# A change to a kernel

A Trainium2 kernel in Tile for eight cores. Each change is traced through the code before it is run; then its result is given, and at the end why.

## The inputs

From the reference program:

~~~python
D_MODEL = 2048
BATCH = 1
SEQ = 256
DEPTH = 2
N_MIXERS = 2
N_HEADS = 16
HEAD_DIM = D_MODEL // N_HEADS
Q_BLOCK = 128
CONV_WIDTH = 3
D_FF = 4 * D_MODEL
N_MOD = 6
RMS_EPS = 1e-6
FORGET_BIAS_CENTER = 3.0
kernel_name = 'fox_shortconv_hybrid_adaln'
_drawn_inputs = setup_float32
def setup_float32(seed: int = 0) -> dict:
    key = jax.random.key(0)
    ks = jax.random.split(key, 16)
    D = D_MODEL
    n_fox = (DEPTH + 1) // 2
    n_conv = DEPTH // 2
    nrm = lambda k, shape, fan_in, mult=1.0: jax.random.normal(k, shape, jnp.float32) * (mult * fan_in ** -0.5)
    return {
        'x': jax.random.normal(ks[0], (BATCH, SEQ, D), jnp.float32),
        'c': jax.random.normal(ks[1], (BATCH, D), jnp.float32),
        'ada_w': nrm(ks[2], (DEPTH, D, N_MOD * D), D, 0.5),
        'ada_b': 0.01 * jax.random.normal(ks[3], (DEPTH, N_MOD * D), jnp.float32),
        'norm_mix': 1.0 + 0.02 * jax.random.normal(ks[4], (DEPTH, D), jnp.float32),
        'norm_mlp': 1.0 + 0.02 * jax.random.normal(ks[5], (DEPTH, D), jnp.float32),
        'fox_w_in': nrm(ks[6], (n_fox, D, 3 * D + N_HEADS), D),
        'fox_b_f': FORGET_BIAS_CENTER + 0.1 * jax.random.normal(ks[7], (n_fox, N_HEADS), jnp.float32),
        'fox_w_out': nrm(ks[8], (n_fox, D, D), D),
        'conv_w_in': nrm(ks[9], (n_conv, D, 3 * D), D),
        'conv_w': nrm(ks[10], (n_conv, CONV_WIDTH, D), CONV_WIDTH),
        'conv_w_out': nrm(ks[11], (n_conv, D, D), D),
        'mlp_w_up': nrm(ks[12], (DEPTH, D, D_FF), D),
        'mlp_w_down': nrm(ks[13], (DEPTH, D_FF, D), D_FF),
        'final_norm': 1.0 + 0.02 * jax.random.normal(ks[14], (D,), jnp.float32),
    }
def setup_float32(seed=0):
    import zlib
    import numpy as np
    out = dict(_drawn_inputs(seed))
    spreads = {}
    factors = {'norm_mix': 4.547, 'norm_mlp': 4.27, 'fox_b_f': 64.0, 'final_norm': 7.657}
    for name, (base, spread) in spreads.items():
        noise = np.random.default_rng([zlib.crc32(name.encode()), seed]).standard_normal(out[name].shape)
        drawn = base * np.exp(spread * noise) if base else spread * noise
        out[name] = __import__('jax').numpy.asarray(drawn.astype(out[name].dtype))
    for name, factor in factors.items():
        out[name] = (out[name] * factor).astype(out[name].dtype)
    return out
def setup_inputs():
    return {k: jnp.asarray(v).astype(jnp.bfloat16) for k, v in setup_float32(0).items()}
~~~

## The kernel

This version passes the check below.

~~~python
from concourse import mybir
import concourse.bass as bass
from concourse.masks import make_identity
from concourse.libnrt import PhysicalAddress, logical_to_physical_core_id, get_dma_mask_from_physical
BF = mybir.dt.bfloat16
HF = mybir.dt.float16
F32 = mybir.dt.float32
U16 = mybir.dt.uint16
ALU = mybir.AluOpType
ACT = mybir.ActivationFunctionType
AX = mybir.AxisListType
GROUPS = [list(range(8))]
D = 2048
TH = 128
NH = 2
EPS = 1e-6
NEG = -1e30
RING = 16
DEPTH_Q = 4
FU = False
F0B = False
F1B = False
F2B = False
FY = False
def input_shard_spec():
    eight = ("core_a", "core_b", "hbm")
    return {
        "norm_mix": (None, eight),
        "norm_mlp": (None, eight),
        "final_norm": (eight,),
        "conv_w": (None, None, eight),
        "fox_w_out": (None, None, eight),
        "conv_w_out": (None, None, eight),
        "mlp_w_up": (None, None, eight),
        "mlp_w_down": (None, eight, None),
    }
class K:
    pass
def fused_send(tc, cc, sem, src_of, dst_of, then=None):
    same = True
    for arm in tc.SwitchCoreId([mybir.EngineType.Pool], n=256):
        me = arm.logical % 8
        base = arm.logical - me
        phys = [logical_to_physical_core_id(base + r, arm.node_id_4, trn_type="TRN2") for r in range(8)]
        mask = min(get_dma_mask_from_physical(arm.pa.phys, p) for p in phys)
        pas = [PhysicalAddress.from_phys(p) for p in phys]
        dst = [bass.Dst(dst_of(me), rid=pas[r].rid, pnc=pas[r].pnc, write_sem=sem.sem) for r in range(8)]
        if same:
            tr = [bass.RemoteDMATransfer(dma_engine_mask=mask, srcs=[src_of(0)], dsts=dst)]
        else:
            tr = [bass.RemoteDMATransfer(dma_engine_mask=mask, srcs=[src_of(r)], dsts=[dst[r]]) for r in range(8)]
        cc.remote_dma_fused(tr)
        if then is not None:
            then()
    return 64
def kernel(tc, ins, outs):
    nc = tc.nc
    out = outs[0]
    nc.scalar.preload_act_table_set("natural_log_exp_and_others")
    from contextlib import ExitStack
    with ExitStack() as es:
        cst = es.enter_context(tc.sbuf_pool(name="cst", bufs=1))
        ring = es.enter_context(tc.sbuf_pool(name="ring", bufs=RING))
        wk = es.enter_context(tc.sbuf_pool(name="wk", bufs=2))
        gp = es.enter_context(tc.sbuf_pool(name="gp", bufs=2))
        pmm = es.enter_context(tc.psum_pool(name="pmm", bufs=4))
        psm = es.enter_context(tc.psum_pool(name="psm", bufs=2))
        pat = es.enter_context(tc.psum_pool(name="pat", bufs=2))
        es.enter_context(tc.manual_schedule(engines={mybir.EngineType.PE, mybir.EngineType.DVE, mybir.EngineType.Activation}))
        def cols(ap2d, off, n):
            return ap2d[:, off:off + n].rearrange("(k p) f -> p k f", p=128)
        def dyn(ap2d, base, n=256):
            return ap2d[:, bass.ds(pid * n + base, n)].rearrange("(k p) f -> p k f", p=128)
        def ada_src(l, c):
            return dyn(ins["ada_w"][l], c * D)
        def up_src(l, j):
            return cols(ins["mlp_w_up"][l], 256 * j, 256)
        def down_src(l, j):
            return ins["mlp_w_down"][l][:, 512 * j:512 * j + 512].rearrange("(k p) f -> p k f", p=128)
        fw = ins["fox_w_in"][0]
        cw = ins["conv_w_in"][0]
        def make_plan(pid):
            A = lambda l, c: (("ada", l, c), ada_src(l, c))
            U = lambda l, j: (("up", l, j), up_src(l, j))
            Dn = lambda l, j: (("down", l, j), down_src(l, j))
            C = lambda i: (("conv", i), dyn(cw, i * D))
            F = lambda i: (("fox", i), dyn(fw, i * D))
            plan = [A(0, 0), A(0, 1), F(0), F(1), F(2), A(0, 2), A(0, 3), (("fox_out",), cols(ins["fox_w_out"][0], 0, 256)), A(0, 4)]
            plan += [U(0, j) for j in range(4)] + [A(0, 5)] + [Dn(0, j) for j in range(4)]
            plan += [A(1, 1), A(1, 0), C(1), C(2), C(0), A(1, 2), (("conv_out",), cols(ins["conv_w_out"][0], 0, 256)), A(1, 4), A(1, 3), (("g1x",), None)]
            plan += [U(1, j) for j in range(4)] + [A(1, 5)] + [Dn(1, j) for j in range(4)]
            return plan
        PRE = ["xt", "xn", "xnT", "hT"]
        state = K()
        state.next = 0
        state.done = 0
        W = {}
        dmas = []
        def throttle(inst, depth=DEPTH_Q):
            if len(dmas) >= depth:
                tc.add_manual_dep(inst.ins, dmas[-depth].ins.name,
                                  mybir.DependencyInfo(mybir.DependencyClass.Sync, mybir.DependencyReason.DATA),
                                  reason="bounded DMA queue")
            dmas.append(inst)
        def load_next():
            key, src = plan[state.next]
            state.next += 1
            if src is None:
                W[key] = ring.tile([128, 16, TH + 4], BF, name="g1x", tag="w")
                return
            kt, n = src.shape[1], src.shape[2]
            t = ring.tile([128, kt, n], BF, name="w", tag="w")
            step = kt // 4
            for i in range(4):
                throttle(nc.sync.dma_start(out=t[:, i * step:(i + 1) * step, :], in_=src[:, i * step:(i + 1) * step, :]),
                         3 if key == ("up", 0, 1) else DEPTH_Q)
            W[key] = t
        def pump():
            while state.next < len(plan) and state.next + len(PRE) < state.done + RING:
                load_next()
        used = set()
        def finish(key):
            used.add(key)
            order = PRE + [k for k, _ in plan]
            while state.done < len(order) and order[state.done] in used:
                state.done += 1
            pump()
        vec = cst.tile([48, 128], BF, name="vec")
        nc.vector.memset(vec[:], 0.0)
        ident_f = cst.tile([128, 128], F32, name="ident_f")
        make_identity(nc, ident_f[:])
        ident = cst.tile([128, 128], BF, name="ident")
        nc.vector.tensor_copy(ident[:], ident_f[:])
        ident_h = cst.tile([128, 128], HF, name="ident_h")
        nc.vector.tensor_copy(ident_h[:], ident_f[:])
        gpid = nc.gpsimd.partition_id()
        vpid = nc.vector.partition_id()
        tpid = nc.tensor.partition_id()
        cvec = cst.tile([16, 128], BF, name="cvec")
        xt = ring.tile([128, NH, D], BF, name="xt", tag="w")
        xn_t = ring.tile([128, NH, D], HF, name="xn", tag="w")
        xnT = ring.tile([128, 16, 256], HF, name="xnT", tag="w")
        hT = ring.tile([128, 16, 256], HF, name="hT", tag="w")
        xin = ins["x"][0]
        am = cst.tile([128, 40], BF, name="am")
        ag0 = cst.tile([128, 8, 40], BF, name="ag0")
        nc.sync.dma_start(out=cvec[:], in_=ins["c"].rearrange("o (k p) -> (o k) p", p=128))
        throttle(nc.sync.dma_start(out=xt[:, 0, :], in_=xin[0:TH, :]))
        pid = nc.sync.partition_id()
        plan = make_plan(pid)
        load_next()
        load_next()
        for i in range(2):
            throttle(nc.sync.dma_start(out=xt[:, 1, 1024 * i:1024 * i + 1024], in_=xin[TH:2 * TH, 1024 * i:1024 * i + 1024]))
        nc.gpsimd.dma_start(out=vec[24:28, :], in_=ins["norm_mix"].rearrange("l (b p) -> (l b) p", p=128))
        nc.gpsimd.dma_start(out=vec[28:32, :], in_=ins["norm_mlp"].rearrange("l (b p) -> (l b) p", p=128))
        nc.gpsimd.dma_start(out=vec[32:34, :], in_=ins["final_norm"].rearrange("(b p) -> b p", p=128))
        nc.gpsimd.dma_start(out=vec[34:40, :], in_=ins["conv_w"][0].rearrange("t (b p) -> (t b) p", p=128))
        for l in range(2):
            nc.gpsimd.dma_start(
                out=vec[12 * l:12 + 12 * l, :],
                in_=ins["ada_b"][l].rearrange("(c f) -> c f", f=D)[:, bass.ds(gpid * 256, 256)].rearrange("c (b p) -> c b p", p=128))
        NMIX, NMLP, NFIN, CONVW = 24, 28, 32, 34
        bft = cst.tile([128, 2], BF, name="bft")
        nc.gpsimd.dma_start(out=am[:, 8:40].rearrange("p (b f) -> p b f", b=2),
                            in_=fw[bass.ds(gpid * 256, 256), 3 * D:3 * D + 16].rearrange("(b p) f -> p b f", p=128))
        nc.gpsimd.dma_start(out=bft[:], in_=ins["fox_b_f"][:, bass.ds(gpid * 2, 2)].to_broadcast([128, 2]))
        load_next()
        load_next()
        load_next()
        pump()
        ones_f = cst.tile([128, 128], F32, name="ones_f")
        nc.vector.memset(ones_f[:], 1.0)
        ones_b = cst.tile([128, 1], BF, name="ones_b")
        nc.vector.memset(ones_b[:], 1.0)
        eps_t = cst.tile([128, 1], F32, name="eps_t")
        nc.vector.memset(eps_t[:], EPS)
        u0 = cst.tile([128, 256], BF, name="u0")
        nc.gpsimd.memset(u0[:], -1.0)
        nc.gpsimd.affine_select(out=u0[:], in_=u0[:], compare_op=ALU.is_ge, fill=0.0, base=0,
                                pattern=[[1, 256]], channel_multiplier=-1)
        u1 = cst.tile([128, 256], BF, name="u1")
        nc.gpsimd.memset(u1[:], -1.0)
        nc.gpsimd.affine_select(out=u1[:], in_=u1[:], compare_op=ALU.is_ge, fill=0.0, base=-128,
                                pattern=[[1, 256]], channel_multiplier=-1)
        mask_f = cst.tile([128, 128], F32, name="mask_f")
        nc.gpsimd.memset(mask_f[:], 0.0)
        nc.gpsimd.affine_select(out=mask_f[:], in_=mask_f[:], compare_op=ALU.is_ge, fill=NEG, base=0,
                                pattern=[[-1, 128]], channel_multiplier=1)
        mask = cst.tile([128, 128], BF, name="mask")
        nc.gpsimd.tensor_copy(mask[:], mask_f[:])
        cu = cst.tile([128, 2, 256 + 2], F32, name="cu")
        nc.gpsimd.memset(cu[:, :, 0:2], 0.0)
        cact = cst.tile([128, 16], HF, name="cact")
        def activate_c():
            pc = psm.tile([128, 16], BF, name="pc", tag="ps")
            nc.tensor.transpose(pc[:], cvec[:], ident[0:16, 0:16])
            cT = cst.tile([128, 16], F32, name="cT")
            nc.vector.tensor_copy(cT[:], pc[:])
            csg = cst.tile([128, 16], F32, name="csg")
            nc.scalar.activation(csg[:], cT[:], ACT.Exp, scale=-1.0)
            nc.vector.tensor_scalar(csg[:], csg[:], 1.0, None, op0=ALU.add)
            nc.vector.reciprocal(csg[:], csg[:])
            nc.vector.tensor_mul(cact[:], csg[:], cT[:])
        vT = cst.tile([128, 48], F32, name="vT")
        def vectors():
            pv = psm.tile([128, 48], BF, name="pv", tag="ps")
            nc.tensor.transpose(pv[:], vec[:], ident[0:48, 0:48])
            nc.vector.tensor_copy(vT[:], pv[:])
        mods = {}
        def warm(n, pool=None, tag="ps"):
            ps = (pool or psm).tile([128, 128], F32, name="warm", tag=tag)
            for i in range(n):
                nc.tensor.matmul(ps[:], ident[:], ident[:], start=True, stop=True)
        def ada(l, c, row=None, out=None):
            w = W[("ada", l, c)]
            ps = pmm.tile([128, 2], F32, name="pada", tag="mm") if (l, c) == (1, 5) else psm.tile([128, 2], F32, name="pada", tag="ps")
            for b in range(2):
                for k in range(16):
                    nc.tensor.matmul(ps[:, b:b + 1], w[:, k, b * 128:(b + 1) * 128], cact[:, k:k + 1],
                                     start=(k == 0), stop=(k == 15))
            m = cst.tile([128, 2], F32, name="mod%d%d" % (l, c)) if out is None else out
            if row is None or out is None:
                bias = vT[:, 12 * l + 2 * c:12 * l + 2 * c + 2] if row is None else bp1[:, row - NMIX:row - NMIX + 2]
                nc.vector.tensor_add(m[:, 0:2], ps[:], bias)
            else:
                for b in range(2):
                    nc.vector.tensor_scalar(m[:, b:b + 1], ps[:, b:b + 1], vT[:, row + b:row + b + 1],
                                            gb[:, row - NMIX + b:row - NMIX + b + 1], op0=ALU.mult, op1=ALU.add)
            mods[l, c] = m
            finish(("ada", l, c))
            return m if row is None else (m, row)
        gb = cst.tile([128, 2], F32, name="gb")
        bp1 = cst.tile([128, 8], F32, name="bp1")
        def gain_bias():
            for i, (l, c) in enumerate(((0, 1), (1, 1), (0, 4), (1, 4))):
                o = 12 * l + 2 * c
                nc.vector.tensor_scalar(bp1[:, 2 * i:2 * i + 2], vT[:, o:o + 2], 1.0, None, op0=ALU.add)
            nc.vector.tensor_mul(gb[:], bp1[:, 0:2], vT[:, NMIX:NMIX + 2])
        def exchange(dst, src, pattern, kind, h, fused=False):
            with tc.collective(replica_groups=GROUPS, shared_outs=[dst], sems=1, stream="h%d" % h) as cc:
                (r,) = cc.sems
                if fused and kind == "repeat":
                    if kind == "repeat":
                        inc = fused_send(tc, cc, r, lambda q: src, lambda me: dst[:, me])
                    else:
                        inc = fused_send(tc, cc, r, lambda q: src[:, q, :], lambda me: dst[:, me, :])
                else:
                    inc = cc.remote_dma_broadcast_einops(dst, src, remote_sem=r, **{kind: pattern})
                cc.wait_inc(r, inc, acquire=[dst])
        xinv = {}
        def xstats(h, part=None):
            if part == 1:
                nc.vector.tensor_scalar(xn_t[:, h, :], xt[:, h, :], xinv[h][:], None, op0=ALU.mult)
                return
            ssq = wk.tile([128, 1], F32, name="ssq")
            junk = gp.tile([128, D], BF, name="junk", tag="dsend")
            nc.scalar.activation(junk[:], xt[:, h, :], ACT.Square, accum_out=ssq[:])
            lnv = wk.tile([128, 1], F32, name="lnv")
            nc.scalar.activation(lnv[:], ssq[:], ACT.Ln, bias=eps_t[:], scale=1.0 / D)
            inv = wk.tile([128, 1], F32, name="inv")
            nc.scalar.activation(inv[:], lnv[:], ACT.Exp, scale=-0.5)
            xinv[h] = inv
            if part is None:
                xstats(h, 1)
        def xtrans(h):
            for g in range(2):
                pt = pmm.tile([128, 8, 128], HF, name="pt", tag="mm")
                for k in range(8):
                    nc.tensor.transpose(pt[:, k, :], xn_t[:, h, (8 * g + k) * 128:(8 * g + k + 1) * 128], ident_h[:])
                eng = nc.vector.tensor_copy if g == 0 else nc.scalar.copy
                eng(xnT[:, 8 * g:8 * g + 8, h * TH:(h + 1) * TH], pt[:])
        def hmod(h):
            ts = slice(h * TH, (h + 1) * TH)
            for k in range(16):
                r, b = divmod(k, 2)
                sc, sh0 = ag0[:, r, 2 * b:2 * b + 2].bitcast(F32), ag0[:, r, 4 + 2 * b:6 + 2 * b].bitcast(F32)
                if k % 4 == 3:
                    nc.gpsimd.tensor_scalar(hT[:, k, ts], xnT[:, k, ts], sc, sh0, op0=ALU.mult, op1=ALU.add)
                elif k % 2 == 0:
                    nc.vector.tensor_scalar(hT[:, k, ts], xnT[:, k, ts], sc, sh0, op0=ALU.mult, op1=ALU.add)
                else:
                    nc.scalar.activation(hT[:, k, ts], xnT[:, k, ts], ACT.Identity, scale=sc, bias=sh0)
        xres = [None, None]
        def residual():
            pr = pmm.tile([128, 2, 256], BF, name="pr", tag="mm")
            for h in range(NH):
                for b in range(2):
                    nc.tensor.transpose(pr[:, b, h * TH:(h + 1) * TH], xt[:, h, bass.ds(tpid * 256 + b * 128, 128)], ident[:])
            for h in range(NH):
                xres[h] = cst.tile([128, 2, TH], F32, name="xres0_%d" % h)
                nc.vector.tensor_copy(xres[h][:], pr[:, :, h * TH:(h + 1) * TH])
        qT = cst.tile([128, 2, 256], HF, name="qT", tag="qT")
        kT = cst.tile([128, 2, 256], HF, name="kT", tag="kT")
        vv = cst.tile([128, NH, 256], HF, name="vv", tag="vv")
        lfb = cst.tile([128, NH, 2, 2, 128], BF, name="lfb")
        def proj_qk(i, h, between=None):
            ts = slice(h * TH, (h + 1) * TH)
            w = W[("fox", i)]
            ps = pmm.tile([128, 2, TH], F32, name="pqk", tag="mm")
            for b in range(2):
                for k in range(16):
                    nc.tensor.matmul(ps[:, b, :], w[:, k, b * 128:(b + 1) * 128], hT[:, k, ts], start=(k == 0), stop=(k == 15))
                if b == 0 and between is not None:
                    between()
            if i == 0:
                nc.scalar.mul(qT[:, :, ts], ps[:], float(128 ** -0.5))
            else:
                nc.vector.tensor_copy(kT[:, :, ts], ps[:])
            if h == 1:
                finish(("fox", i))
        def proj_v(h):
            ts = slice(h * TH, (h + 1) * TH)
            w = W[("fox", 2)]
            ps = pmm.tile([128, 256], F32, name="pvv", tag="mm")
            for k in range(16):
                nc.tensor.matmul(ps[:], hT[:, k, ts], w[:, k, :], start=(k == 0), stop=(k == 15))
            nc.scalar.copy(vv[:, h, :], ps[:])
            if h == 1:
                finish("hT")
                finish(("fox", 2))
        def forget(h):
            ts = slice(h * TH, (h + 1) * TH)
            ps = psm.tile([128, 16], F32, name="pfg", tag="ps")
            for k in range(16):
                nc.tensor.matmul(ps[:], hT[:, k, ts], ag0[:, k // 2, 8 + 16 * (k % 2):24 + 16 * (k % 2)], start=(k == 0), stop=(k == 15))
            z = wk.tile([128, 2], F32, name="z")
            nc.vector.tensor_add(z[:], ps[:, bass.ds(vpid * 2, 2)], bft[:])
            az = wk.tile([128, 2], F32, name="az")
            nc.scalar.activation(az[:], z[:], ACT.Abs)
            nc.scalar.activation(az[:], az[:], ACT.Exp, scale=-1.0)
            nc.scalar.activation(az[:], az[:], ACT.Ln, bias=1.0)
            lf = wk.tile([128, 2], F32, name="lf")
            nc.vector.scalar_tensor_tensor(lf[:], z[:], 0.0, az[:], op0=ALU.min, op1=ALU.subtract)
            lw = lf[:].rearrange("p (b o) -> p b o", o=1).to_broadcast([128, 2, 128])
            nc.vector.tensor_copy(lfb[:, h, 0], lw)
            nc.vector.tensor_sub(lfb[:, h, 1], lw, lfb[:, h, 0])
        pn_, sc_ = {}, {}
        def scores(h):
            nk = (h + 1) * TH
            ts = slice(h * TH, (h + 1) * TH)
            sc_[h] = []
            for hd in range(2):
                s = pat.tile([128, 256], F32, name="psc", tag="pa")
                sc_[h].append(s)
                for e in range(2):
                    nc.tensor.matmul(s[:, 0:nk], lfb[:, 0, e, hd, :], u0[:, 0:nk], start=(e == 0), stop=False)
                    if h == 1:
                        nc.tensor.matmul(s[:, 0:nk], lfb[:, 1, e, hd, :], u1[:, 0:nk], start=False, stop=False)
                nc.tensor.matmul(s[:, ts], ident[:], mask[:], start=False, stop=False)
                nc.tensor.matmul(s[:, 0:nk], qT[:, hd, ts], kT[:, hd, 0:nk], start=False, stop=True)
        def softmax(h):
            nk = (h + 1) * TH
            mx = wk.tile([128, 2], F32, name="mx")
            pexp = wk.tile([128, 2, 256], HF, name="pexp")
            sm = wk.tile([128, 2], F32, name="sm")
            pn = wk.tile([128, 2, 256], HF, name="pn")
            for hd in range(2):
                s = sc_[h][hd]
                nc.vector.reduce_max(mx[:, hd:hd + 1], s[:, 0:nk], axis=AX.X)
                nc.vector.tensor_scalar(mx[:, hd:hd + 1], mx[:, hd:hd + 1], -1.0, None, op0=ALU.mult)
                nc.scalar.activation(pexp[:, hd, 0:nk], s[:, 0:nk], ACT.Exp, bias=mx[:, hd:hd + 1],
                                     accum_out=sm[:, hd:hd + 1])
            for hd in range(2):
                nc.vector.reciprocal(sm[:, hd:hd + 1], sm[:, hd:hd + 1])
                nc.vector.tensor_scalar(pn[:, hd, 0:nk], pexp[:, hd, 0:nk], sm[:, hd:hd + 1], None, op0=ALU.mult)
            pn_[h] = pn
        pTs_ = {}
        def ptrans(h):
            pn = pn_[h]
            pT = pat.tile([128, 2, 2, 128], HF, name="pTp", tag="pa")
            pTs = wk.tile([128, 2, 2, 128], HF, name="pTs")
            for hd in range(2):
                for kb in range(h + 1):
                    nc.tensor.transpose(pT[:, hd, kb, :], pn[:, hd, kb * TH:(kb + 1) * TH], ident_h[:])
            nc.vector.tensor_copy(pTs[:, :, 0:h + 1, :], pT[:, :, 0:h + 1, :])
            pTs_[h] = pTs
        def pv(h):
            pTs = pTs_[h]
            po = pat.tile([128, 2, TH], F32, name="po", tag="pa")
            for hd in range(2):
                for kb in range(h + 1):
                    nc.tensor.matmul(po[:, hd, :], vv[:, kb, hd * 128:(hd + 1) * 128], pTs[:, hd, kb, :],
                                     start=(kb == 0), stop=(kb == h))
            o = gp.tile([128, 2, TH], HF, name="osend", tag="osend")
            nc.vector.tensor_copy(o[:], po[:])
            return o
        sq_, ss_ = {}, {}
        def sumsq(h):
            ps = psm.tile([128, 1], F32, name="pss", tag="ps")
            for b in range(2):
                nc.tensor.matmul(ps[:], sq_[h][:, b, :], ones_b[:], start=(b == 0), stop=(b == 1))
            ss_[h] = ps
        msg_ = {}
        def mnew(h):
            msg_[h] = gp.tile([128, 2, TH + 4], BF, name="msg", tag="msg")
        def mshift(h, sh):
            nc.vector.tensor_copy(msg_[h][:, :, TH + 2:TH + 4], sh[:].rearrange("p (b o) -> p b o", o=1).to_broadcast([128, 2, 2]))
        def mscale(h, a, bs=(0, 1)):
            am_, row = a
            for b in bs:
                nc.vector.tensor_scalar(msg_[h][:, b, 2:TH + 2], xres[h][:, b, :], am_[:, b:b + 1], vT[:, row + b:row + b + 1],
                                        op0=ALU.mult, op1=ALU.mult)
        def residual_step(h, name, tag, gate, a, product):
            xn = cst.tile([128, 2, TH], F32, name=name, tag=tag)
            sq = wk.tile([128, 2, TH], BF, name="sq", tag="sq")
            old, xres[h], sq_[h] = xres[h], xn, sq
            for b in range(2):
                ps = pmm.tile([128, TH], F32, name="pres", tag="mm")
                product(b, ps)
                nc.vector.scalar_tensor_tensor(xn[:, b, :], ps[:], gate[:, b:b + 1], old[:, b, :], op0=ALU.mult, op1=ALU.add)
                nc.scalar.activation(sq[:, b, :], xn[:, b, :], ACT.Square)
                if a is not None:
                    mscale(h, a, (b,))
        def mfill(h):
            m = msg_[h]
            nc.vector.tensor_copy(m[:, :, 0:2].bitcast(F32), ss_[h][:].rearrange("p (b o) -> p b o", o=1).to_broadcast([128, 2, 1]))
            return m[:]
        def msend(h, fused=False):
            m = mfill(h)
            g = gp.tile([128, 16, TH + 4], BF, name="g%d" % h, tag="g")
            exchange(g[:].bitcast(U16).rearrange("p (r b) t -> p r b t", b=2), m.bitcast(U16), "R p b t -> S p R b t", "repeat", h, fused)
            return g
        def msg_tiles():
            gs = [gp.tile([128, 16, TH + 4], BF, name="g%d" % h, tag="g") for h in range(NH)]
            return gs, [g[:].bitcast(U16).rearrange("p (r b) t -> p r b t", b=2) for g in gs]
        def msg_in(cc, sem, h, gu):
            return cc.remote_dma_broadcast_einops(gu[h], mfill(h).bitcast(U16), remote_sem=sem, repeat="R p b t -> S p R b t")
        def inv_of(ssum):
            lnv = wk.tile([128, 1], F32, name="lnv2")
            n = ssum.shape[0]
            nc.scalar.activation(lnv[0:n], ssum, ACT.Ln, bias=eps_t[0:n], scale=1.0 / D)
            inv = wk.tile([128, 1], F32, name="inv2", tag="inv3", bufs=3)
            nc.scalar.activation(inv[0:n], lnv[0:n], ACT.Exp, scale=-0.5)
            return inv
        def token_inv(g):
            ss = wk.tile([128, 1], F32, name="ss")
            part = g[:].rearrange("p (r b) t -> p r b t", b=2)[:, :, 0, 0:2].bitcast(F32)
            nc.vector.reduce_sum(ss[:], part, axis=AX.XY)
            return inv_of(ss[:])
        def diag_inv(g, mid=None):
            inv = token_inv(g)
            if mid is not None:
                mid()
            dg = wk.tile([128, 128], F32, name="dg")
            nc.vector.tensor_scalar(dg[:], ident_f[:], inv[:], None, op0=ALU.mult)
            return dg
        def inv_bcast(dg, pool=None, tag="ps"):
            ps = (pool or psm).tile([128, 128], F32, name="pib", tag=tag)
            nc.tensor.matmul(ps[:], ones_f[:], dg[:], start=True, stop=True)
            ib = wk.tile([128, 128], F32, name="ib")
            nc.scalar.copy(ib[:], ps[:])
            return ib
        def mixer_out(key, src, gate, h, l, a=None):
            w = W[key]
            def product(b, ps):
                for k in range(16):
                    nc.tensor.matmul(ps[:], w[:, k, b * 128:(b + 1) * 128], src[:, k // 2, k % 2, :], start=(k == 0), stop=(k == 15))
            residual_step(h, "xmid%d_%d" % (l, h), "xmid%d" % h, gate, a, product)
            if h == 1:
                finish(key)
        def proj_mm(key, g, last, between=None):
            w = W[key]
            ps = []
            for b in range(2):
                ps.append(pmm.tile([128, TH + 1], F32, name="pup", tag="mm"))
                for k in range(16):
                    nc.tensor.matmul(ps[b][:], w[:, k, b * 128:(b + 1) * 128], g[:, k, 2:TH + 3],
                                     start=(k == 0), stop=(k == 15))
                if b == 0 and between is not None:
                    between()
            if last:
                finish(key)
            return ps
        def times_inv(ps, ib, name, then):
            t = wk.tile([128, 2, TH], F32, name=name)
            for b in range(2):
                nc.vector.tensor_mul(t[:, b, :], ps[b][:, 0:TH], ib[:])
                then(b, t[:, b, :], ps[b][:, TH:TH + 1])
        def up_evac(ps, ib, u, j):
            t2 = wk.tile([128, 2, TH], F32, name="t2")
            times_inv(ps, ib, "t1", lambda b, t, c: nc.vector.tensor_scalar(t2[:, b, :], t, c, 0.0, op0=ALU.add, op1=ALU.max))
            nc.scalar.activation(u[:, 2 * j:2 * j + 2, :], t2[:], ACT.Square)
        def down(l, h, j, u, s, last, t0=0, tn=TH, gates=None):
            w = W[("down", l, j)]
            for q in range(2):
                k0 = 4 * j + 2 * q
                if gates is None:
                    ps = pmm.tile([128, 2, TH], F32, name="pdn", tag="mm")
                for b in range(2):
                    po = pmm.tile([128, TH], F32, name="pdg", tag="mm") if gates is not None else ps[:, b, :]
                    for k in range(8):
                        nc.tensor.matmul(po[:, 0:tn], w[:, k, (2 * q + b) * 128:(2 * q + b + 1) * 128], u[:, k, t0:t0 + tn],
                                         start=(k == 0), stop=(k == 7))
                    if gates is None:
                        continue
                    gt = gates[:, k0 + b:k0 + b + 1]
                    if b == 0:
                        nc.scalar.activation(s[:, k0 + b, 0:tn], po[:, 0:tn], ACT.Copy, scale=gt)
                    else:
                        nc.vector.tensor_scalar(s[:, k0 + b, 0:tn], po[:, 0:tn], gt, None, op0=ALU.mult)
                if gates is None:
                    (nc.scalar.copy, nc.vector.tensor_copy)[q](s[:, k0:k0 + 2, 0:tn], ps[:, :, 0:tn])
            if last:
                finish(("down", l, j))
        def dsend(s, h, fused):
            rg = gp.tile([128, 8, 256], BF, name="rg%d" % h, tag="ex", bufs=4)
            exchange(rg[:], s[:].rearrange("p (r b) t -> p r (b t)", b=2), "R p S f -> S p R f", "rearrange", h, fused)
            return rg
        def reduce(l, h, rg, gate, a=None):
            def product(b, ps):
                for r in range(8):
                    nc.tensor.matmul(ps[:], ident[:], rg[:, r, b * TH:(b + 1) * TH], start=(r == 0), stop=(r == 7))
            residual_step(h, "xend%d_%d" % (l, h), "xend%d" % h, gate, a, product)
        cst_ = {}
        def conv_c(h, ps, ib):
            z = wk.tile([128, 2, TH], F32, name="czc")
            times_inv(ps, ib, "t1", lambda b, t, c: nc.vector.tensor_scalar(z[:, b, :], t, c, None, op0=ALU.add))
            cst_["z"] = z
        def conv_u(h, ps, ib):
            z = cst_["z"]
            o0 = h * TH
            times_inv(ps, ib, "t1", lambda b, t, c: nc.vector.scalar_tensor_tensor(
                cu[:, b, 2 + o0:2 + o0 + TH], t, c, z[:, b, :], op0=ALU.add, op1=ALU.mult))
            cst_["acc"] = wk.tile([128, 2, TH], F32, name="acc")
        def conv_taps(h):
            o0 = h * TH
            acc = cst_["acc"]
            for b in range(2):
                nc.scalar.activation(acc[:, b, :], cu[:, b, o0:o0 + TH], ACT.Copy, scale=vT[:, CONVW + b:CONVW + 1 + b])
            for t_ in (1, 2):
                for b in range(2):
                    nc.vector.scalar_tensor_tensor(acc[:, b, :], cu[:, b, o0 + t_:o0 + t_ + TH],
                                                   vT[:, CONVW + 2 * t_ + b:CONVW + 2 * t_ + b + 1],
                                                   acc[:, b, :], op0=ALU.mult, op1=ALU.add)
        def conv_b(h, ps, ib):
            y = gp.tile([128, 2, TH], BF, name="ysend", tag="osend")
            acc = cst_["acc"]
            t = wk.tile([128, 2, TH], F32, name="t1")
            for b in range(2):
                nc.vector.tensor_mul(t[:, b, :], ps[b][:, 0:TH], ib[:])
            for b in range(2):
                nc.vector.scalar_tensor_tensor(y[:, b, :], t[:, b, :], ps[b][:, TH:TH + 1], acc[:, b, :], op0=ALU.add, op1=ALU.mult)
            return y
        def ysend(h, y, fused):
            yg = gp.tile([128, 8, 2, TH], BF, name="yg%d" % h, tag="ex", bufs=4)
            exchange(yg[:], y[:], "R p b t -> S p R b t", "repeat", h, fused)
            return yg
        frow = cst.tile([128, 256], F32, name="frow")
        def row_diag(v):
            dgs = []
            for b in range(2):
                dgs.append(wk.tile([128, 128], F32, name="dgr", tag="dg"))
                nc.vector.tensor_scalar(dgs[b][:], ident_f[:], v[:, b:b + 1], None, op0=ALU.mult)
            return dgs
        def row_of(dgs):
            ps = pmm.tile([128, 2, 128], F32, name="prow", tag="mm")
            for b in range(2):
                nc.tensor.matmul(ps[:, b, :], ones_f[:], dgs[b][:], start=True, stop=True)
            return ps
        hl_ = {}
        def split_x(h):
            t = cst.tile([128, 2, 2, TH], BF, name="hl%d" % h, tag=("qT", "kT")[h])
            nc.vector.tensor_copy(t[:, 0], xres[h][:])
            nc.vector.tensor_sub(t[:, 1], xres[h][:], t[:, 0])
            hl_[h] = t
        acc_ = {}
        def start_acc(i, h, t0, tn):
            pool, tag = ((pat, "pa"), (psm, "ps"), (pmm, "mm"))[i]
            acc_[i] = [pool.tile([128, 128], F32, name="plr%d" % i, tag=tag) for _ in range(2)]
            for b in range(2):
                for e in range(2):
                    nc.tensor.matmul(acc_[i][b][0:tn, :], hl_[h][:, e, b, t0:t0 + tn], ident[:], start=(e == 0), stop=False)
        def last_reduce(rg, i, tn, wait):
            pss = acc_[i]
            wait()
            m = gp.tile([128, 256], BF, name="fmsg", tag="fmsg", bufs=3)
            ss = wk.tile([128, 2], F32, name="fss", bufs=3)
            for b in range(2):
                ps = pss[b]
                for r in range(8):
                    nc.tensor.matmul(ps[0:tn, :], rg[:, r, b, :], ident[:], start=False, stop=(r == 7))
                sq = wk.tile([128, 128], BF, name="fsq", tag="sq")
                nc.scalar.activation(sq[0:tn], ps[0:tn], ACT.Square, accum_out=ss[0:tn, b:b + 1])
                nc.vector.tensor_mul(m[0:tn, 128 * b:128 * b + 128], ps[0:tn], frow[0:tn, 128 * b:128 * b + 128])
            return m, ss
        def final_inv(tn, sg):
            ss = wk.tile([128, 1], F32, name="ssf", bufs=3)
            nc.vector.reduce_sum(ss[0:tn], sg[0:tn], axis=AX.XY)
            return inv_of(ss[0:tn])
        def final(row0, tn, g, cuts, split, inv):
            ot = ring.tile([128, 8, 256], BF, name="ot", tag="w")
            for q, (r0, r1) in enumerate(cuts):
                if q == 0 or r1 < 8:
                    nc.vector.tensor_scalar(ot[0:tn, r0:r1], g[0:tn, r0:r1, 0:256], inv[0:tn], None, op0=ALU.mult)
                else:
                    nc.scalar.activation(ot[0:tn, r0:r1], g[0:tn, r0:r1, 0:256], ACT.Copy, scale=inv[0:tn])
            for r0, r1 in (cuts if split else ((0, 8),)):
                nc.sync.dma_start(out=out[0, row0:row0 + tn, 256 * r0:256 * r1],
                                  in_=ot[0:tn, r0:r1].rearrange("p r f -> p (r f)"))
        activate_c()
        xstats(0)
        xtrans(0)
        vectors()
        gain_bias()
        ada(0, 0, None, am[:, 4:8].bitcast(F32))
        ada(0, 1, NMIX, am[:, 0:4].bitcast(F32))
        exchange(ag0[:].bitcast(U16), am[:].bitcast(U16), "R p f -> S p R f", "repeat", 0)
        warm(28)
        xstats(1, 0)
        hmod(0)
        xstats(1, 1)
        def second_half():
            xtrans(1)
            finish("xn")
            hmod(1)
            finish("xnT")
        def pv0():
            o = pv(0)
            late.append(fused_send(tc, cc, sems[2], lambda q: o[:], lambda me: og0[:, me]))
        late = []
        gs, gu = msg_tiles()
        og0, og1 = [gp.tile([128, 8, 2, TH], HF, name="og%d" % h, tag="ex", bufs=4) for h in range(NH)]
        cc_es = ExitStack()
        cc = cc_es.enter_context(tc.collective(replica_groups=GROUPS, shared_outs=gu + [og0[:], og1[:]], sems=4, stream="h1"))
        sems = list(cc.sems)
        proj_qk(0, 0, second_half)
        proj_qk(1, 0)
        forget(0)
        forget(1)
        residual()
        finish("xt")
        proj_qk(0, 1)
        scores(0)
        softmax(0)
        proj_v(0)
        ada(0, 2)
        ptrans(0)
        proj_qk(1, 1, pv0)
        scores(1)
        softmax(1)
        proj_v(1)
        ptrans(1)
        sh = ada(0, 3)
        o1 = pv(1)
        mnew(0)
        mshift(0, sh)
        cc.wait_inc(sems[2], late.pop(), acquire=[og0[:]])
        mixer_out(("fox_out",), og0, mods[0, 2], 0, 0)
        a = ada(0, 4, NMLP)
        mscale(0, a)
        sumsq(0)
        m0 = mfill(0).bitcast(U16)
        c0 = []
        cy = fused_send(tc, cc, sems[3], lambda q: o1[:], lambda me: og1[:, me],
                        lambda: c0.append(cc.remote_dma_broadcast_einops(gu[0], m0, remote_sem=sems[0], repeat="R p b t -> S p R b t")))
        c0 = c0[0]
        warm(24)
        mnew(1)
        mshift(1, sh)
        dgs = row_diag(vT[:, NFIN:NFIN + 2])
        cc.wait_inc(sems[3], cy, acquire=[og1[:]])
        mixer_out(("fox_out",), og1, mods[0, 2], 1, 0, a)
        prow = row_of(dgs)
        sumsq(1)
        c1 = msg_in(cc, sems[1], 1, gu)
        nc.vector.tensor_copy(frow[:], prow[:].rearrange("p b t -> p (b t)"))
        class MLP:
            def __init__(self, l):
                self.l = l
                self.us = [wk.tile([128, 8, TH], BF, name="u", tag="u") for _ in range(2)]
                self.ds = [gp.tile([128, 16, TH], BF, name="dsend", tag="dsend") for _ in range(2)]
                self.ib = [None, None]
            def up(self, h, j, g, last, between=None, mid=None, fill=None):
                if j == 0 and between is None:
                    dg = diag_inv(g)
                ps = proj_mm(("up", self.l, j), g, last, between)
                if j == 0 and between is not None:
                    dg = diag_inv(g, mid)
                if fill is not None:
                    fill()
                if j == 0:
                    self.ib[h] = inv_bcast(dg, *((pmm, "mm") if self.l else ()))
                up_evac(ps, self.ib[h], self.us[h], j)
            def down(self, h, j, last):
                down(self.l, h, j, self.us[h], self.ds[h], last)
            def send(self, h):
                return dsend(self.ds[h], h, False)
        M = MLP(0)
        g0, g1 = gs
        cc.wait_inc(sems[0], c0, acquire=[gu[0]])
        M.up(0, 0, g0, False)
        M.up(0, 1, g0, False)
        cc.wait_inc(sems[1], c1, acquire=[gu[1]])
        cc_es.close()
        M.up(1, 0, g1, True)
        M.up(1, 1, g1, True)
        for j in (2, 3):
            M.up(0, j, g0, False)
            M.up(1, j, g1, True)
        ada(0, 5)
        for j in range(4):
            M.down(0, j, False)
        rg0 = M.send(0)
        M.down(1, 0, True)
        M.down(1, 1, True)
        gs, gu = msg_tiles()
        g0, g1 = gs
        rg1 = gp.tile([128, 8, 256], BF, name="rg1", tag="ex", bufs=4)
        yg0 = gp.tile([128, 8, 2, TH], BF, name="yg0", tag="ex", bufs=4)
        with tc.collective(replica_groups=GROUPS, shared_outs=[gu[0], rg1[:], gu[1], yg0[:]], sems=4, stream="h1") as cc:
            sems = list(cc.sems)
            reduce(0, 0, rg0, mods[0, 5])
            a = ada(1, 1, NMIX + 2)
            mnew(0)
            mscale(0, a)
            sumsq(0)
            sh = ada(1, 0)
            mshift(0, sh)
            c0 = msg_in(cc, sems[0], 0, gu)
            M.down(1, 2, True)
            M.down(1, 3, True)
            cr = cc.remote_dma_broadcast_einops(rg1[:], M.ds[1][:].rearrange("p (r b) t -> p r (b t)", b=2),
                                                remote_sem=sems[1], rearrange="R p S f -> S p R f")
            cc.wait_inc(sems[0], c0, acquire=[gu[0]])
            dg0 = diag_inv(g0)
            ps = proj_mm(("conv", 1), g0, False)
            ib0 = inv_bcast(dg0)
            conv_c(0, ps, ib0)
            ps = proj_mm(("conv", 2), g0, False)
            conv_u(0, ps, ib0)
            cc.wait_inc(sems[1], cr, acquire=[rg1[:]])
            mnew(1)
            mshift(1, sh)
            reduce(0, 1, rg1, mods[0, 5], a)
            late = []
            def msg1():
                sumsq(1)
                late.append(msg_in(cc, sems[2], 1, gu))
            msg1()
            ps = proj_mm(("conv", 0), g0, False)
            conv_taps(0)
            yA = conv_b(0, ps, ib0)
            cy = fused_send(tc, cc, sems[3], lambda q: yA[:], lambda me: yg0[:, me])
            cc.wait_inc(sems[2], late.pop(), acquire=[gu[1]])
            cc.wait_inc(sems[3], cy, acquire=[yg0[:]])
        cg1 = g1
        g0 = gp.tile([128, 16, TH + 4], BF, name="g0", tag="g")
        g1 = W[("g1x",)]
        gu = [g[:].bitcast(U16).rearrange("p (r b) t -> p r b t", b=2) for g in (g0, g1)]
        yg1 = gp.tile([128, 8, 2, TH], BF, name="yg1", tag="ex", bufs=4)
        with tc.collective(replica_groups=GROUPS, shared_outs=[yg1[:]] + gu, sems=3, stream="h0") as cc:
            sems = list(cc.sems)
            warm(16)
            dg1 = diag_inv(cg1)
            ps = proj_mm(("conv", 1), cg1, True)
            ib1 = inv_bcast(dg1)
            conv_c(1, ps, ib1)
            ps = proj_mm(("conv", 2), cg1, True)
            conv_u(1, ps, ib1)
            conv_taps(1)
            ps = proj_mm(("conv", 0), cg1, True)
            yB = conv_b(1, ps, ib1)
            ada(1, 2)
            a = ada(1, 4, NMLP + 2)
            mnew(0)
            mixer_out(("conv_out",), yg0, mods[1, 2], 0, 1, a)
            split_x(0)
            sh = ada(1, 3)
            sumsq(0)
            m0 = mfill(0).bitcast(U16)
            mshift(0, sh)
            c0 = []
            def message():
                c0.append(sum(cc.remote_dma_broadcast_einops(gu[0][:, :, :, w], m0[:, :, w], remote_sem=sems[1],
                                                             repeat="R p b t -> S p R b t")
                              for w in (slice(0, TH + 2), slice(TH + 2, TH + 4))))
            cy = fused_send(tc, cc, sems[0], lambda q: yB[:], lambda me: yg1[:, me], message)
            c0 = c0[0]
            M = MLP(1)
            start_acc(0, 0, 0, TH)
            warm(9, pmm, "mm")
            mnew(1)
            mshift(1, sh)
            cc.wait_inc(sems[0], cy, acquire=[yg1[:]])
            mixer_out(("conv_out",), yg1, mods[1, 2], 1, 1, a)
            late = []
            def msg1():
                sumsq(1)
                late.append(msg_in(cc, sems[2], 1, gu))
            cc.wait_inc(sems[1], c0, acquire=[gu[0]])
            M.up(0, 0, g0, False, msg1, lambda: split_x(1), lambda: start_acc(1, 1, 0, 64))
            M.up(0, 1, g0, False)
            cc.wait_inc(sems[2], late.pop(), acquire=[gu[1]])
        M.up(1, 0, g1, True)
        M.up(1, 1, g1, True)
        M.up(0, 2, g0, False)
        M.up(1, 2, g1, True)
        M.up(0, 3, g0, False)
        ada(1, 5)
        gall = cst.tile([128, 8, 2], F32, name="gall")
        exchange(gall[:], mods[1, 5][:], "R p f -> S p R f", "repeat", 0)
        gates = gall[:].rearrange("p r b -> p (r b)")
        M.up(1, 3, g1, True)
        finish(("g1x",))
        both = M.ds[1][:].rearrange("p k t -> p (k t)").rearrange("p (i k t) -> p i k t", i=2, k=16)
        parts = [(0, 0, TH, M.ds[0][:]), (1, 0, 64, both[:, 0]), (1, 64, 64, both[:, 1])]
        rgs = [gp.tile([128, 8, 2, tn], BF, name="rgt%d" % i, tag="ex", bufs=4) for i, (_, _, tn, _) in enumerate(parts)]
        fgs = [ring.tile([128, 8, 256], BF, name="fg%d" % i, tag="w") for i in range(3)]
        sgs = [cst.tile([128, 8, 2], F32, name="sg%d" % i) for i in range(3)]
        outs_ = []
        for i, (_, _, tn, _) in enumerate(parts):
            outs_ += [rgs[i][:].rearrange("p r b t -> p r (b t)"), fgs[i][0:tn].bitcast(U16), sgs[i][0:tn]]
        with tc.collective(replica_groups=GROUPS, shared_outs=outs_, sems=6, stream="h0") as cc:
            incs = {}
            def tail_send(i):
                s_ = parts[i][3]
                incs[i] = cc.remote_dma_broadcast_einops(outs_[3 * i], s_.rearrange("p (r b) t -> p r (b t)", b=2),
                                                         remote_sem=cc.sems[2 * i], rearrange="R p S f -> S p R f")
            def tail_reduce(i):
                _, _, tn, _ = parts[i]
                m, ss = last_reduce(rgs[i], i, tn, lambda: cc.wait_inc(cc.sems[2 * i], incs[i], acquire=[outs_[3 * i]]))
                incs[3 + i] = cc.remote_dma_broadcast_einops(outs_[3 * i + 1], m[0:tn].bitcast(U16),
                                                             remote_sem=cc.sems[2 * i + 1], repeat="R p f -> S p R f")
                incs[3 + i] += cc.remote_dma_broadcast_einops(outs_[3 * i + 2], ss[0:tn], remote_sem=cc.sems[2 * i + 1],
                                                              repeat="R p f -> S p R f")
            def tail_inv(i):
                cc.wait_inc(cc.sems[2 * i + 1], incs[3 + i], acquire=outs_[3 * i + 1:3 * i + 3])
                return final_inv(parts[i][2], sgs[i])
            def tail_final(i, row0, cuts, split, inv):
                final(row0, parts[i][2], fgs[i], cuts, split, inv)
            for j in range(2):
                down(1, 0, j, M.us[0], parts[0][3], False, gates=gates)
                for i in (1, 2):
                    down(1, 1, j, M.us[1], parts[i][3], i == 2, 64 * i - 64, 64, gates)
            for j in (2, 3):
                down(1, 0, j, M.us[0], parts[0][3], False, gates=gates)
            tail_send(0)
            for i, j in ((1, 2), (2, 2), (1, 3)):
                down(1, 1, j, M.us[1], parts[i][3], i == 2, 64 * i - 64, 64, gates)
            tail_send(1)
            down(1, 1, 3, M.us[1], parts[2][3], True, 64, 64, gates)
            tail_send(2)
            tail_reduce(0)
            start_acc(2, 1, 64, 64)
            tail_reduce(1)
            tail_reduce(2)
            i0 = tail_inv(0)
            i1 = tail_inv(1)
            tail_final(0, 0, ((0, 3), (3, 6), (6, 8)), True, i0)
            i2 = tail_inv(2)
            tail_final(1, TH, ((0, 8),), False, i1)
            tail_final(2, TH + 64, ((0, 6), (6, 8)), False, i2)
~~~

## The check

Each version is built for the chip and then run in the instruction-level simulator with its race detector on. The run must end, and the outputs must be finite and agree with the reference within bounds. A version can fail by a data race, a semaphore race, a deadlock, NaN or inf, wrong values, a read of memory that it has not written, or a refusal by the build. The simulator fills memory that was never written with NaN and refuses most reads of bytes that still belong to an earlier tile. Tile gives a tile its slot at its first write; tiles of one tag take their slots in the order in which the code first writes them, while other ready work may be reordered; a deadlock over slots is found when the kernel is built. The race detector takes semaphore waits and drains, with what follows from them, as order. Queue order serves between TensorE's matmuls and transposes, except in the row-tile case below; on another engine it does not order a compute instruction's write after an earlier compute instruction's read, whatever the distance. It also counts as data races, when nothing orders them, two engines on one PSUM bank and 32-partition quadrant, reads included; two matmuls from different row tiles of one tiling mode into one bank and quadrant; and two Pool instructions in which different Q7 cores both read or both write the same 16 partitions, the cores being counted from each operand's start partition. A wait on an engine's compute instruction covers its earlier compute instructions. Most reads of SBUF or PSUM bytes last written under another tensor's name are refused, padding included.

## Change 1, to the kernel above

~~~diff
--- before.py
+++ after.py
@@ -661,10 +661,10 @@
         dgs = row_diag(vT[:, NFIN:NFIN + 2])
         cc.wait_inc(sems[3], cy, acquire=[og1[:]])
         mixer_out(("fox_out",), og1, mods[0, 2], 1, 0, a)
-        prow = row_of(dgs)
-        sumsq(1)
-        c1 = msg_in(cc, sems[1], 1, gu)
-        nc.vector.tensor_copy(frow[:], prow[:].rearrange("p b t -> p (b t)"))
+        late = []
+        def msg1():
+            sumsq(1)
+            late.append(msg_in(cc, sems[1], 1, gu))
         class MLP:
             def __init__(self, l):
                 self.l = l
@@ -689,9 +689,11 @@
         M = MLP(0)
         g0, g1 = gs
         cc.wait_inc(sems[0], c0, acquire=[gu[0]])
-        M.up(0, 0, g0, False)
+        M.up(0, 0, g0, False, msg1)
         M.up(0, 1, g0, False)
-        cc.wait_inc(sems[1], c1, acquire=[gu[1]])
+        prow = row_of(dgs)
+        nc.vector.tensor_copy(frow[:], prow[:].rearrange("p b t -> p (b t)"))
+        cc.wait_inc(sems[1], late.pop(), acquire=[gu[1]])
         cc_es.close()
         M.up(1, 0, g1, True)
         M.up(1, 1, g1, True)
~~~

### Trace

1. Hunks in order.
 - Hunk 1: the straight-line `row_of(dgs)`, `sumsq(1)`, `msg_in(cc, sems[1], 1, gu)` and the `frow` copy go. A closure `msg1` does `sumsq(1)` and `late.append(msg_in(...))`. It touches psm tag "ps", the msg tile, sems[1], gu[1].
 - Hunk 2: `M.up(0, 0, g0, False, msg1)` passes a `between`. `row_of(dgs)` (pmm tag "mm") and the `frow` copy now follow `M.up(0, 1, g0, False)`. The wait on sems[1] takes `late.pop()`.

2. Names. `late = []` rebinds the list that `pv0` closed over. `pv0` ran inside `proj_qk(1, 1, pv0)`, and its entry was popped at `cc.wait_inc(sems[2], late.pop(), ...)`, so nothing is lost. `msg1` runs once, in `proj_mm` at `if b == 0 and between is not None`, and appends once before the single pop. The later `msg1` definitions come after this call. This closes.

3. Does the send of message 1 after `cc.wait_inc(sems[0], c0, acquire=[gu[0]])` make a ring across cores? sems[0] is fed by message 0, which every core issues in the `then` of the `fused_send` on sems[3], before this point and without needing message 1. Each core can thus reach its own message 1, and sems[1] still has one kind of increment and one wait. No ring across cores comes from this.

4. Is message 1 complete when sent? `mfill(1)` copies `ss_[1]` into columns 0:2; `mshift(1, sh)` wrote columns 130:132; `mixer_out(..., 1, 0, a)` ran `mscale` for b=0,1 over columns 2:130. All precede `msg1`. `sq_[1]` was written in the same `mixer_out`. The bytes are covered.

5. PSUM. `mixer_out` took two "mm" tiles, pup b=0 a third, pup b=1 a fourth; `sumsq(1)` uses "ps", freed by the `mfill` copy on VectorE. `inv_bcast` for l=0 uses psm, "ps" again. In `M.up(0, 1)` the two pup tiles reuse the freed pres slots. `prow` follows the evacuation of the first pups. No PSUM slot is held by something later.

6. The branch in `up`. Before, `between is None`, so `dg = diag_inv(g)` came ahead of `proj_mm`; now it comes after, by `if j == 0 and between is not None`. `inv_bcast` still follows `diag_inv`. That order is consistent in itself.

7. The moved `row_of(dgs)`: what does `dgs` hold meanwhile? `row_diag` makes `wk.tile([128, 128], F32, name="dgr", tag="dg")` twice, and `wk` has `bufs=2`. `diag_inv` makes `dg = wk.tile([128, 128], F32, name="dg")`, whose default tag is "dg" too. So the three tiles share two slots:
 - dgs[0], written at `row_diag`: slot 0.
 - dgs[1]: slot 1.
 - dg for g0, written in `M.up(0, 0)`: must take the slot of dgs[0].

8. When is dgs[0] released? Its only reader is the matmul in `row_of`, `nc.tensor.matmul(ps[:, b, :], ones_f[:], dgs[b][:], ...)`. In the old code that stood before `M.up(0, 0)`, so both slots were free by the time dg was written. Now it stands after `M.up(0, 1)`.

9. Could TensorE run `row_of` early and free the slot? `tc.manual_schedule(engines={PE, DVE, Activation})` keeps PE, DVE and Activation in code order. PE order: up(0,0) pup b=0, pss, pup b=1, pib of `inv_bcast(dg)`, up(0,1) pups, prow. DVE order: mfill, token sum, dg write, the `up_evac` steps, the `frow` copy.

10. The ring:
 - the dg write on VectorE waits for the slot of dgs[0];
 - that slot waits for the prow matmul on TensorE;
 - prow sits behind `nc.tensor.matmul(ps[:], ones_f[:], dg[:], ...)` in TensorE's order;
 - that pib matmul waits for the dg write.
 Every edge is fixed by code order, data or slot, and no timing opens it. With a third slot it would not exist, but `dg` and `dgr` carry no `bufs` override, unlike "inv3".

11. Remaining place: `frow` is first read in `last_reduce`, far later, so its later write is harmless. No new operand kinds appear: prow is PSUM read by VectorE as before.

12. Weighing: names, message bytes, semaphores and PSUM close. The tag "dg" cycle holds on every schedule and is met when slots are assigned at build, before any simulation. The forecast is a deadlock over the two "dg" slots at the first `diag_inv(g0)`.

Verdict before the run: it deadlocks (chance of passing: 3 in 100).

### Result

The version deadlocked.

~~~text
concourse.bass_interp.DeadlockException: Deadlock detected!
Tile dg_1886 (needed by I-1887, InstTensorScalarPtr from kernel.py::446) is waiting for a slot of tag 'dg' (without tag= or offset=, a tile's tag is its name) of pool 'wk' (bufs=2); all of that tag's slots are held by dgr_1779, dgr_1781.
Tile w_1987 (needed by I-1988, InstDMACopy from kernel.py::115) is waiting for a slot of tag 'w' (without tag= or offset=, a tile's tag is its name) of pool 'ring' (bufs=16); all of that tag's slots are held by w_1066, w_1071, w_1076, w_1081, w_1086, w_1091, w_1096, w_1143, w_1826, w_1831, w_202, w_207, w_212, w_593, w_598, w_603.
Tile g0_2490 (needed by I-2494, InstRemoteDMABroadcastHostgenTriggerAnt from kernel.py::713) is waiting for a slot of tag 'g' of pool 'gp' (bufs=2); all of that tag's slots are held by g0_419, g1_420.
Tile g1_2491 (needed by I-2494, InstRemoteDMABroadcastHostgenTriggerAnt from kernel.py::713) is waiting for a slot of tag 'g' of pool 'gp' (bufs=2); all of that tag's slots are held by g0_419, g1_420.
If the tiles on a line above must be live at the same time, raise bufs= for their tag or give some of them another tag.
Core 0, ins I-1889, InstMatmult from kernel.py::450 deadlocked waiting for instruction I-1887, InstTensorScalarPtr from kernel.py::446 to complete in instruction I-1889
Core 0, ins I-1891, InstTensorCopy from kernel.py::452 deadlocked waiting for instruction I-1889, InstMatmult from kernel.py::450 to complete in instruction I-1891
Core 0, ins I-1894, InstTensorTensor from kernel.py::478 deadlocked waiting for instruction I-1891, InstTensorCopy from kernel.py::452 to complete in instruction I-1894
Core 0, ins I-1894, InstTensorTensor from kernel.py::478 deadlocked waiting for instruction I-1887, InstTensorScalarPtr from kernel.py::446 to start in instruction I-1894
Core 0, ins I-1895, InstTensorScalarPtr from kernel.py::482 deadlocked waiting for instruction I-1894, InstTensorTensor from kernel.py::478 to complete in instruction I-1895
[cut]
~~~

## Trying a fix

Steps 7 to 10 found this fault. Tile dg_1886, written by I-1887, waits because dgr_1779 and dgr_1781 hold both "dg" slots. Their reader, `row_of(dgs)`, stands behind the matmul I-1889, which waits for I-1887. The matmul must precede `M.up(0, 0, ...)`; its evacuation need not.

~~~diff
--- before.py
+++ after.py
@@ -690,8 +690,8 @@
         g0, g1 = gs
         cc.wait_inc(sems[0], c0, acquire=[gu[0]])
+        prow = row_of(dgs)
         M.up(0, 0, g0, False, msg1)
+        nc.vector.tensor_copy(frow[:], prow[:].rearrange("p b t -> p (b t)"))
         M.up(0, 1, g0, False)
-        prow = row_of(dgs)
-        nc.vector.tensor_copy(frow[:], prow[:].rearrange("p b t -> p (b t)"))
         cc.wait_inc(sems[1], late.pop(), acquire=[gu[1]])
         cc_es.close()
~~~

The two `dgr` tiles are read before `diag_inv(g0)` in TensorE order, so both "dg" slots come free without waiting for `dg`. No SBUF is added. `prow` holds one of four "mm" slots beside the two `pup` tiles of `M.up(0, 0)`, and the copy frees it before `M.up(0, 1)`. The other waiting tiles look like followers of the stall. The message's late send keeps its own semaphore, so what remains is an unseen second fault. Chance of passing: 92 in 100.

The patched version passed the check.

The run confirms that both "dg" slots come free in time, and the check found no second fault. The patched version was not run on a chip. The patch cures the fault. It gives up placing the `prow` matmuls behind message 1 and the up products. "The matmul must precede `M.up(0, 0, ...)`" is too strong: inside `msg1` it would also precede `diag_inv`. "Before `diag_inv(g0)` in TensorE order" is loose: `diag_inv` has no TensorE work, and what the `prow` matmuls now precede in that order is the `inv_bcast` matmul that reads `dg`. The new place of the `frow` copy was not tested alone.

## Why change 1 failed

A tile without `tag=` or `offset=` takes its name as its tag, so `row_diag` and `diag_inv` share the two slots of "dg", and a slot comes free only after its tile's last reader. The rule comes from the code and the message. Before the change `row_of(dgs)` stood ahead of `M.up(0, 0, ...)` on TensorE, so both slots were released without waiting for `dg`.

On a chip. The build stops while the instructions are being ordered, so no program exists and nothing reaches a chip.

The trace in hindsight. The forecast was right, and by the true cause. Steps 7 to 10 decided it.

Not exact: step 4, "All precede `msg1`." The `mfill(1)` copy runs inside `msg1`, in `msg_in`, ahead of the broadcast; the `mshift` and `mscale` writes precede the call. The bytes are covered all the same. Step 7 says that dg "must take the slot of dgs[0]"; either slot would serve, but both wait for the `prow` matmuls.

No second fault was named, and the run of the patched version showed none. That version keeps `msg1` as `between`, so the pass bears out steps 2 and 3 on names and semaphores.

To carry over. When a tile's last reader is moved later past code that writes other tiles, list every tile that shares its tag, a default tag being the name, and check that the moved reader does not stand, on an engine kept in code order, behind work that waits, directly or through other work, for the slot it would free.
